# A change to a kernel

A Trainium2 kernel in Tile. Each change is traced through the code before it is run; then its result is given, and at the end why.

## The inputs

From the reference program:

~~~python
D_MODEL = 1024
BATCH = 1
SEQ = 128
DEPTH = 2
DEC_BATCH = 1
DEC_SEQ = 512
PAST_LEN = 128
GRID_W = 64
N_EVEN = (DEPTH + 1) // 2
N_ODD = DEPTH // 2
EPS = 1e-6
ROPE_BASE = 10000.0
Q_BLOCK = 128
F32 = jnp.float32
MLA_HEADS = 8
MLA_NOPE = 64
MLA_ROPE = 32
MLA_QK = MLA_NOPE + MLA_ROPE
MLA_V = 64
Q_LORA = 384
KV_LORA = 256
GDN_HEADS = 8
GDN_DK = 64
GDN_DV = 64
GDN_CONV = 3
GDN_CHUNK = 64
MLSTM_HEADS = 8
MLSTM_DK = 64
MLSTM_DV = 128
MLSTM_CHUNK = 64
D_FF = -(-8 * D_MODEL // (3 * 256)) * 256
EVEN_SIZES = (Q_LORA, KV_LORA, MLA_ROPE, GDN_HEADS * GDN_DK, GDN_HEADS * GDN_DK,
              GDN_HEADS * GDN_DV, GDN_HEADS * GDN_DV, 2 * GDN_HEADS, 2 * GDN_HEADS)
EVEN_IN = sum(EVEN_SIZES)
EVEN_MIX = MLA_HEADS * MLA_V + GDN_HEADS * GDN_DV
GDN_CONV_CH = GDN_HEADS * (2 * GDN_DK + GDN_DV)
ODD_SIZES = (MLSTM_HEADS * MLSTM_DK, MLSTM_HEADS * MLSTM_DK, MLSTM_HEADS * MLSTM_DV,
             MLSTM_HEADS * MLSTM_DV, 4 * MLSTM_HEADS)
~~~

The reference program's inputs, by name, type and shape:

~~~text
x_prompt: float32 [1, 128, 1024]
x_sample: float32 [1, 512, 1024]
c: float32 [1, 1024]
c_ctx: float32 [1024]
cache_mla_ckv: float32 [1, 1, 128, 256]
cache_mla_krope: float32 [1, 1, 128, 32]
state_gdn: float32 [1, 1, 2, 8, 64, 64]
state_mlstm_C: float32 [1, 1, 2, 8, 64, 128]
state_mlstm_n: float32 [1, 1, 2, 8, 64]
state_mlstm_m: float32 [1, 1, 2, 8]
norm_mix: float32 [2, 1024]
norm_ffn: float32 [2, 1024]
w_ada: float32 [2, 1024, 6144]
b_ada: float32 [2, 6144]
w_ffn_in: float32 [2, 1024, 5632]
w_ffn_out: float32 [2, 2816, 1024]
w_even_in: float32 [1, 1024, 2752]
w_even_out: float32 [1, 1024, 1024]
mla_q_a_norm: float32 [1, 384]
mla_kv_a_norm: float32 [1, 256]
w_mla_uq: float32 [1, 384, 768]
w_mla_ukv: float32 [1, 256, 1024]
mla_q_norm: float32 [1, 96]
mla_k_norm: float32 [1, 96]
gdn_conv: float32 [1, 3, 1536]
gdn_a_log: float32 [1, 2, 8]
gdn_dt_bias: float32 [1, 2, 8]
gdn_out_norm: float32 [1, 64]
w_odd_in: float32 [1, 1024, 3104]
w_odd_out: float32 [1, 1024, 1024]
mlstm_gate_bias: float32 [1, 4, 8]
mlstm_out_norm: float32 [1, 1024]
~~~

## The kernel

This version passes the check below. Parts that the changes do not touch are left out, as marked.

~~~python
from contextlib import ExitStack
import numpy as np
import concourse.bass as bass
import concourse.tile as tile
from concourse import mybir
F32 = mybir.dt.float32
F32R = mybir.dt.float32r
AF = mybir.ActivationFunctionType
ALU = mybir.AluOpType
AX = mybir.AxisListType
PSUM = bass.MemoryType.PSUM
DRAM = bass.MemoryType.DRAM
P = 128
DM = 1024
KD = 8
TS = 512
TP = 128
T = TS + TP
NT = 5
DFF = 2816
NF = 22
EPS = 1e-6
BIG = 1e30
# ... lines 24 to 30 stand in the diff
PARAM_COLS = {}
def _consts():
    p = np.arange(P)
    s, t = p[:, None], p[None, :]
    same = (s // 64) == (t // 64)
    t64 = np.arange(64)[None, :]
    p64 = (p % 64)[:, None]
    rows = np.arange(TS) // 64
    cols = np.arange(TS) % 64
# ... lines 40 to 46 left out
    sn = np.sin(ang).reshape(4, P, 2, 2, 8).copy()
    sn[:, :, :, 0] *= -1
    sin[:, 1:5] = sn.reshape(4, P, 32).transpose(1, 0, 2)
    groups = {
# ... lines 51 to 55 left out
        "conste": [
            ("mf", same & (s <= t)),
            ("mb", same & (s >= t)),
            ("ms", same),
            ("ch0", (s < 64) & (t >= 0)),
            ("ch1", (s >= 64) & (t >= 0)),
# ... lines 62 to 80 left out
    for gn, parts in groups.items():
        off = 0
        for n, a in parts:
            CONST_COLS[n] = (gn, off, a.shape[1])
            off += a.shape[1]
        r[gn] = np.concatenate([a.astype(np.float32) for _, a in parts], axis=1)
# ... lines 87 to 94 left out
def _prep(inp):
# ... lines 96 to 112 left out
    parts = [
        ("nmix", np.concatenate([_fm(g["norm_mix"][l]) for l in range(2)], 1)),
# ... lines 115 to 130 left out
    for n, a in parts:
        PARAM_COLS[n] = (off, a.shape[1])
        off += a.shape[1]
    d["params"] = np.concatenate(parts and [a for _, a in parts], axis=1)
# ... lines 135 to 138 left out
    cq, ckv, kr, gq, gk, gv, gz, ga, gb = np.split(we, np.cumsum([384, 256, 32, 512, 512, 512, 512, 16])[:], axis=1)
    sl = lambda a: a.reshape(DM, 2, 8)[:, :, SLOT].reshape(DM, 16)
    small = np.concatenate([kr, sl(ga), sl(gb), np.zeros((DM, 64), f)], axis=1)
# ... lines 142 to 147 left out
    q, k, v, o, gates = np.split(wo, np.cumsum([512, 512, 1024, 1024]), axis=1)
    gates = np.concatenate([gates, np.zeros((DM, 96), f)], axis=1)
# ... lines 150 to 171 left out
def _finish(r):
    y = r["yT"].reshape(P, KD, T).transpose(1, 0, 2).reshape(DM, T)
    ys = np.ascontiguousarray(y[:, :TS].T)[None]
    yp = np.ascontiguousarray(y[:, TS:].T)[None]
# ... lines 176 to 182 left out
class K:
    def __init__(s, nc, tc, I, O, es, dbg=None):
# ... lines 185 to 190 left out
        s.ps = s.pool("ps", 1, space=PSUM)
        s.pa = s.ps.tile([P, 512], F32, name="pa", tag="pa", bufs=1)
        s.plan, s.parts, s.gen = [], [], None
# ... lines 194 to 198 left out
    def pool(s, name, bufs, es=None, **kw):
        if s.flip and "space" not in kw:
            kw["side"] = "left" if kw.get("side") == "right" else "right"
        if "space" not in kw or kw["space"] == PSUM:
            kw.setdefault("reuse_waits", "tile")
        return (es or s.es).enter_context(s.tc.tile_pool(name=name, bufs=bufs, **kw))
    def load_consts(s, gn, pool):
        t = s.groups[gn] = pool.tile(list(s.I[gn].shape), F32, name=gn)
        s.nc.sync.dma_start(t, s.I[gn])
    def c(s, n):
        gn, o, w = CONST_COLS[n]
        return s.groups[gn][:, o:o + w]
    def p(s, n):
        o, w = PARAM_COLS[n]
        return s.params[:, o:o + w]
# ... lines 214 to 216 left out
    def mm(s):
        return s.ps.tile([P, 2, 512], F32, name=s.nm("mm"), tag="mm", bufs=2)
    def p1(s):
        return s.ps.tile([P, 512], F32, name=s.nm("p1"), tag="p1", bufs=3)
    def bank(s):
        s.turn = (s.turn + 1) % 5
        return (s.mm()[:, 0] if s.turn % 2 else s.p1())[:, :320]
    def t(s, pool, shape, tag, bufs, dt=F32):
        return pool.tile(shape, dt, name=s.nm(tag), tag=tag, bufs=bufs)
# ... lines 226 to 230 left out
    def cut(s, raw, hi, lo):
        s.nc.scalar.copy(hi, raw)
        s.nc.vector.tensor_sub(lo, raw, hi.bitcast(F32))
    def plain(s, key, src, shape):
        raw = s.t(s.w, shape, "wr", WR)
        s.nc.sync.dma_start(raw, src)
        yield 2
        hi, lo = s.slot(shape), s.slot(shape)
        s.cut(raw, hi, lo)
        s.parts.append((2, key, hi, lo))
    def quads(s, key, src):
        nc = s.nc
        raw = [s.t(s.w, [P, KD, P], "wr", WR) for _ in range(2)]
# ... lines 244 to 247 left out
        def comb(x, y, op, eng):
            o = tmp()
            eng.tensor_tensor(o, x, y, op=op)
            return o
        s1 = comb(a21, a22, ALU.add, nc.vector)
        s2 = comb(s1, a11, ALU.subtract, nc.gpsimd)
        s3 = comb(a11, a21, ALU.subtract, nc.gpsimd)
        s4 = comb(a12, s2, ALU.subtract, nc.gpsimd)
        for x in (a11, s1, s2, a12, s3, s4, a22):
            yield 1
# ... lines 258 to 266 stand in the diff
                s.gen = s.quads(key, src) if key[0] == "fs" else s.plain(key, src, shape)
                s.need = next(s.gen)
            if sum(p[0] for p in s.parts) + s.need > WS:
                return
            s.need = next(s.gen, None)
            if s.need is None:
                s.gen = None
    def wload(s, key):
        s.feed()
        _, k, hi, lo = s.parts.pop(0)
        assert k == key, (k, key)
        return hi, lo
    def prod(s, out, wh, wl, op, nk, n):
        for k in range(nk):
            for q, (a, p) in enumerate(((wh, 0), (wh, 1), (wl, 0))):
                s.nc.tensor.matmul(out, a[:, k, :], op(k, n, p), start=(k == 0 and q == 0), stop=(k == nk - 1 and q == 2))
    def lin(s, key, op, nk):
        wh, wl = s.wload(key)
        ps = s.mm()
        for k in range(nk):
            for q, (a, p) in enumerate(((wh, 0), (wh, 1), (wl, 0))):
# ... lines 288 to 293 stand in the diff
        for n, i in jobs:
            o = s.bank()
            s.prod(o, *ws[i], op, nk, n)
            evac(i, n, o)
            if hooks and (n, i) in hooks:
                hooks[n, i]()
    def rms(s, xs, nfeat, pool, tags=(("acc", 1), ("sq", 2))):
        nc = s.nc
        acc = s.t(pool, [P, T], *tags[0])
        for i, x in enumerate(xs):
            if i == 0:
                nc.scalar.activation(acc, x, AF.Square)
            else:
                sq = s.t(pool, [P, T], *tags[1])
                nc.scalar.activation(sq, x, AF.Square)
                nc.vector.tensor_add(acc, acc, sq)
        ps = s.p1()
        for j in range(NT):
            nc.tensor.matmul(ps[:, j:j + 1], acc[:, j * P:(j + 1) * P], s.c("ones")[:, 0:1], start=True, stop=True)
        ms = s.t(pool, [P, NT], "ms", 2)
        nc.vector.tensor_scalar(ms, ps[:, :NT], 1.0 / nfeat, EPS, op0=ALU.mult, op1=ALU.add)
        r = s.t(pool, [P, NT], "rs", 2)
        nc.gpsimd.tensor_tensor(r, ms, s.c("mhalf")[:, :NT], op=ALU.pow)
        return r
    def rb(s, r, pool, tag=("dg", 1)):
        nc = s.nc
        dg = s.t(pool, [P, NT, P], *tag)
        nc.vector.tensor_tensor(dg, s.c("ident").unsqueeze(1).to_broadcast([P, NT, P]),
                                r.unsqueeze(2).to_broadcast([P, NT, P]), op=ALU.mult)
        rb = s.mm()
        nc.tensor.matmul(rb[:, 0, :512], s.c("ones"), dg[:, 0:4, :], start=True, stop=True)
        nc.tensor.matmul(rb[:, 1, :128], s.c("ones"), dg[:, 4, :], start=True, stop=True)
        return rb
    def norm_mod(s, xs, sw, sh, hi, lo, pool, own=False):
        nc = s.nc
        rb = s.rb(s.rms(xs, DM, pool), pool, ("sq", 2) if own else ("dg", 1))
        for k in range(KD):
            t = xs[k] if own else s.t(pool, [P, T], "nt", 2)
            for i, (a, b) in enumerate(((0, TS), (TS, T))):
                nc.vector.scalar_tensor_tensor(t[:, a:b], in0=xs[k][:, a:b], scalar=sw[:, k, i:i + 1],
                                               in1=rb[:, i, :b - a], op0=ALU.mult, op1=ALU.mult)
            for i, (a, b) in enumerate(((0, TS), (TS, T))):
                nc.scalar.activation(hi[:, k, a:b], t[:, a:b], AF.Identity, bias=sh[:, k, i:i + 1])
                nc.vector.scalar_tensor_tensor(lo[:, k, a:b], in0=t[:, a:b], scalar=sh[:, k, i:i + 1],
                                               in1=hi[:, k, a:b].bitcast(F32), op0=ALU.add, op1=ALU.subtract)
    def split(s, full, hi, lo):
        s.nc.scalar.copy(hi, full)
        s.nc.vector.tensor_sub(lo, full, hi.bitcast(F32))
    def ada_init(s):
        nc = s.nc
        cs = s.t(s.base, [P, KD, 32], "cond", 1)
        nc.sync.dma_start(cs, s.I["cond"])
        s.cs = cs
        nc.scalar.activation(s.cs, cs, AF.Silu)
        s.ada = [s.t(s.base, [P, 48, 2], f"ada{l}", 1) for l in range(2)]
# ... lines 349 to 361 stand in the diff
                nc.sync.dma_start(w.rearrange("p (j n) -> p j n", j=2),
# ... lines 363 to 368 stand in the diff
                                 start=(k == 0), stop=(k == KD - 1))
            if k < KD - 1:
# ... lines 371 to 377 stand in the diff
            for j in range(2):
                k0 = j * 8 + b * 4 if b < 2 else b * 8 + j * 4
                ba = s.p("bada")[:, l * 48 + k0:l * 48 + k0 + 4].rearrange("p (g i) -> p g i", i=2)
                nc.vector.tensor_tensor(
                    s.ada[l][:, k0:k0 + 4, :].rearrange("p (g i) r -> p g i r", i=2),
                    tr[:, 2 * j:2 * j + 2], ba.unsqueeze(3).to_broadcast([P, 2, 2, 2]), op=ALU.add)
    def vec(s, l, j):
        return s.ada[l][:, j * 8:(j + 1) * 8, :]
    def scale_w(s, l, j, w):
        r = s.t(s.base, [P, 8, 2], f"sw{l}_{j}", 1)
        s.nc.vector.scalar_tensor_tensor(r, in0=s.vec(l, j), scalar=1.0, in1=w.unsqueeze(2).to_broadcast([P, 8, 2]),
                                         op0=ALU.add, op1=ALU.mult)
        return r
# ... lines 391 to 394 left out
    def tail(s, keys, op, nk, X, gate, norm=None):
        G = 3 if norm else 0
        for o, key in enumerate(keys[:KD - G]):
            ps = s.lin(key, op, nk)
            for n in range(2):
                s.resid(X[:, o, :], ps[:, n], gate, o, n)
                if norm:
                    norm.sq(o, n)
        if not norm:
            return
        def evac(i, n, ps):
            s.resid(X[:, KD - G + i, :], ps, gate, KD - G + i, n)
            norm.sq(KD - G + i, n)
        s.halves(keys[KD - G:], op, nk, evac, {(1, 0): lambda: norm.stats(0), (1, 1): lambda: norm.apply(0)})
    def ffn(s, l, X, norm, ef, nxt=None):
# ... lines 410 to 413 left out
        with ExitStack() as es:
            g2 = s.vec(l, 5)
# ... lines 416 to 422 left out
            def up(f):
                h_, l_ = s.t(ap, [P, T], "ah", 7, F32R), s.t(ap, [P, T], "al", 7, F32R)
                s.split(vs.pop(f), h_, l_)
                ah.append(h_)
                al.append(l_)
# ... lines 428 to 435 left out
            def block(f):
# ... lines 437 to 440 left out
                add = lambda eng, o, x, y: eng.tensor_tensor(o, x, y, op=ALU.add)
                def mul(b):
                    out = s.bank()
                    s.prod(out, *s.wload(key), lambda k, n, p: norm.F[b][:, p, k, :], 4, 0)
                    return out
                p1, p5, u1, u2, c22, c21 = (tmp(x) for x in ("p1", "p5", "u1", "u2", "c22", "c21"))
                nc.scalar.copy(p1, mul("B11"))
                nc.scalar.copy(p5, mul("T1"))
                add(nc.vector, u1, mul("T2"), p1)
                add(nc.vector, a0, mul("B21"), p1)
# ... lines 451 to 460 left out
            for (f0, nf) in FFG:
# ... lines 462 to 465 left out
                for f in range(1 if f0 == 0 else f0, f0 + nf):
# ... lines 467 to 469 left out
                    if f not in vs:
                        pg = s.lin(("fi", l, f, 0), op, KD)
                        nc.scalar.activation(n2(val(f)), pg[:, :, :320], AF.Silu)
# ... lines 473 to 482 left out
def operand(hi, lo):
    return lambda k, n, p: (hi, lo)[p][:, k, 320 * n:320 * n + 320]
HALF = {0: ((0, 0, 320),), 1: ((0, 320, TS), (1, TS, T))}
class Norm:
# ... lines 487 to 490 left out
    def init(s, pool):
        s.hi = s.k.t(pool, [P, KD, T], "hi", 1, F32R)
        s.lo = s.k.t(pool, [P, KD, T], "lo", 1, F32R)
        s.op = operand(s.hi, s.lo)
    def sq(s, o, n):
# ... lines 496 to 504 left out
    def stats(s, n):
        k, nc = s.k, s.k.nc
        ps = k.p1()
        for j, a in enumerate((0, 128, 192)):
            nc.tensor.matmul(ps[:, j:j + 1], s.acc[n][:, a:a + P], k.c("ones")[:, 0:1], start=True, stop=True)
        ms = k.t(s.b, [P, 3], "nms", 2)
        nc.vector.tensor_scalar(ms, ps[:, :3], 1.0 / DM, EPS, op0=ALU.mult, op1=ALU.add)
        s.r = k.t(s.b, [P, 3], "nrs", 2)
        nc.gpsimd.tensor_tensor(s.r, ms, k.c("mhalf")[:, :3], op=ALU.pow)
    def apply(s, n):
# ... lines 515 to 520 left out
        rb = k.p1()
        nc.tensor.matmul(rb[:, :320], k.c("ones"), dg, start=True, stop=True)
        s.rb = rb
        s.put(n)
    def scaled(s, o, n):
        k = s.k
        t = k.t(s.b, [P, 320], "nsq", 2)
        for i, a, b in HALF[n]:
            k.nc.vector.scalar_tensor_tensor(t[:, a - 320 * n:b - 320 * n], in0=s.X[:, o, a:b], scalar=s.sw[:, o, i:i + 1],
                                             in1=s.rb[:, a - 320 * n:b - 320 * n], op0=ALU.mult, op1=ALU.mult)
        return t
    def put(s, n):
        nc = s.k.nc
        for o in range(KD):
            t = s.scaled(o, n)
            for i, a, b in HALF[n]:
                tt = t[:, a - 320 * n:b - 320 * n]
                nc.scalar.activation(s.hi[:, o, a:b], tt, AF.Identity, bias=s.sh[:, o, i:i + 1])
                nc.vector.scalar_tensor_tensor(s.lo[:, o, a:b], in0=tt, scalar=s.sh[:, o, i:i + 1],
                                               in1=s.hi[:, o, a:b].bitcast(F32), op0=ALU.add, op1=ALU.subtract)
class NormF(Norm):
# ... lines 542 to 544 left out
    def op(s, k, n, p):
        i, j = k // 4, k % 4
        return s.b12[j][:, p] if (i, n) == (0, 1) else s.F[f"B{i + 1}{n + 1}"][:, p, j, :]
    def put(s, n):
        k, nc = s.k, s.k.nc
        def full(o, b_):
            t = s.scaled(o, n)
# ... lines 552 to 554 left out
        if n == 0:
            for o in range(KD):
                full(o, s.b0[:, o, :])
                F = s.F["B11" if o < 4 else "B21"]
                k.split(s.b0[:, o, :], F[:, 0, o % 4, :], F[:, 1, o % 4, :])
# ... lines 560 to 562 left out
        for j in range(4):
            b = pair()
            full(j, b[:, 0])
            s.b12.append(k.t(s.ap, [P, T], "al", 7, F32R).rearrange("p (i t) -> p i t", i=2))
            k.split(b[:, 0], s.b12[j][:, 0], s.b12[j][:, 1])
            full(j + 4, b[:, 1])
            k.split(b[:, 1], s.F["B22"][:, 0, j, :], s.F["B22"][:, 1, j, :])
            u, v = pair(), pair()
            tt = nc.gpsimd.tensor_tensor
            tt(u[:, 0], b[:, 0], s.b0[:, j, :], op=ALU.subtract)
            tt(u[:, 1], b[:, 1], u[:, 0], op=ALU.subtract)
            tt(v[:, 0], b[:, 1], b[:, 0], op=ALU.subtract)
            tt(v[:, 1], s.b0[:, j + 4, :], u[:, 1], op=ALU.subtract)
            for x, nm in ((u[:, 0], "T1"), (u[:, 1], "T2"), (v[:, 0], "T3"), (v[:, 1], "T4")):
                k.split(x, s.F[nm][:, 0, j, :], s.F[nm][:, 1, j, :])
EVEN_ORDER = [0] + list(range(6, 14)) + [1, 2, 3, 4, 5] + list(range(14, 22)) + ["uq", "ukv"]
def plan(I):
    r = []
    for u in EVEN_ORDER:
# ... lines 582 to 585 left out
        else:
            r.append((("even", u), I["w_even"][u], [P, KD, P]))
# ... lines 588 to 598 left out
def body(nc, tc, I, O, dbg=None):
    with ExitStack() as es:
# ... lines 601 to 606 left out
        def nxt():
            return Norm(s, X, s.scale_w(1, 1, s.p("nmix")[:, 8:16]), s.vec(1, 0), s.pool("oh", 1, x1, side="right"), s.pool("ow", 1, xw, side="right"))
# ... lines 609 to 613 left out
def even_mixer(s):
# ... lines 615 to 621 left out
    with ExitStack() as es:
# ... lines 623 to 626 left out
        EGL = s.t(bp, [P, 2, 2, NT, 4], "EGL", 1)
        rq = s.t(bp, [P, NT, 8], "rq", 1)
        g = s.t(bp, [P, 2, NT, 8], "g", 1)
        gc = s.t(bp, [P, 2, NT, 8], "gc", 1)
        b2 = s.t(bp, [P, 2, NT, 8], "b2", 1)
        Bp = s.pool("ebg", 1, es)
        Bg = [s.t(Bp, [P, 32, 64], f"B{i}", 1) for i in range(3)]
        eh = es.enter_context(ExitStack())
        hp = s.pool("eh", 1, eh, side="right")
        hi = s.t(hp, [P, KD, T], "hi", 1, F32R)
# ... lines 637 to 653 stand in the diff
            for n in ("qnr", "knr"):
                cw = s.t(bp, [P, 6, 32], "cw" + n, 1)
                sw = s.t(bp, [P, 6, 2, 2, 8], "sw" + n, 1)
                w = s.p(n)
                nc.gpsimd.tensor_tensor(cw, cosv, w.unsqueeze(1).to_broadcast([P, 6, 32]), op=ALU.mult)
                wv = w.rearrange("p (a b i) -> p a b i", a=2, b=2)
# ... lines 660 to 672 stand in the diff
        sh4 = [P, 2, NT, 8]
        v4 = lambda a: a.rearrange("p t (d s) -> p d t s", d=2)
        pb = lambda n: s.p(n).rearrange("p (d s) -> p d s", d=2).unsqueeze(2).to_broadcast(sh4)
        fl = lambda a: a.rearrange("p d t s -> p (d t s)")
        f2 = lambda a: a.rearrange("p t s -> p (t s)")
        with ExitStack() as ec:
            cp = s.pool("ec", 1, ec)
            pads = [s.t(cp, [P, 643], f"pad{i}", 1) for i in range(2)]
            for p_ in pads:
                nc.gpsimd.memset(p_[:, 0:1], 0.0)
                nc.gpsimd.memset(p_[:, 513:514], 0.0)
                nc.gpsimd.memset(p_[:, 642:643], 0.0)
# ... lines 685 to 691 stand in the diff
            nc.vector.tensor_copy(sm, pt[:, :320].rearrange("p (t k) -> p t k", t=NT))
            nc.sync.dma_start(O["nkr"], sm[:, 4, 0:32])
            x = s.t(cp, sh4, "gx", 1)
            nc.vector.tensor_tensor(x, v4(sm[:, :, 32:48]), pb("dtb"), op=ALU.add)
            sp = softplus(s, cp, x, sh4)
            nA = s.t(cp, [P, 2, 8], "nA", 1)
            nc.scalar.activation(nA, s.p("alog").rearrange("p (d s) -> p d s", d=2), AF.Exp)
            nc.vector.tensor_scalar_mul(nA, nA, -1.0)
            nc.vector.tensor_tensor(g, sp, nA.unsqueeze(2).to_broadcast(sh4), op=ALU.mult)
# ... lines 701 to 733 stand in the diff
                for j in (1, 2):
                    nc.vector.scalar_tensor_tensor(y, in0=pad[:, j:j + 641], scalar=cw[:, ch * 3 + j:ch * 3 + j + 1],
                                                   in1=y, op0=ALU.mult, op1=ALU.add)
                th = s.t(cp, [P, 641], "th", 1)
                nc.scalar.activation(th, y, AF.Tanh, scale=0.5)
# ... lines 739 to 742 left out
                for a0, b0, o0 in ((0, TS, 0), (513, 641, TS)):
                    nc.vector.scalar_tensor_tensor(dst[:, o0:o0 + b0 - a0], in0=th[:, a0:b0], scalar=1.0,
                                                   in1=y[:, a0:b0], op0=ALU.add, op1=ALU.mult)
                if kind != "v":
                    sq = s.t(cp, [P, 641], "th", 1)[:, :T]
                    nc.scalar.activation(sq, dst, AF.Square)
                def post():
                    if kind != "v":
                        if b == 0:
                            pS[kind] = s.p1()
                        pv = pS[kind][:, :40].rearrange("p (t a b) -> p t a b", t=NT, a=2)
                        for t in range(NT):
                            nc.tensor.matmul(pv[:, t, :, b], sq[:, t * P:(t + 1) * P], c("sel"), start=True, stop=True)
                    if kind == "q":
                        return
                    fac = (ed if kind == "k" else vm).rearrange("p d t (a b) -> p d t a b", a=2)[..., b]
                    pt = [s.p1(), s.p1()]
                    o = s.t(cp, [P, NT, 2, 2, 64], "vk", 2)
                    for t in range(NT):
                        nc.tensor.transpose(pt[t // 4][:, (t % 4) * P:(t % 4) * P + P], dst[:, t * P:(t + 1) * P], c("ident"))
                    for d in range(2):
                        nc.vector.tensor_tensor(o[:, 0:4, d], pt[0].rearrange("p (t a e) -> p t a e", t=4, a=2),
                                                fac[:, d, 0:4].unsqueeze(3).to_broadcast([P, 4, 2, 64]), op=ALU.mult)
                    nc.vector.tensor_tensor(o[:, 4], pt[1][:, :P].rearrange("p (a e) -> p a e", a=2).unsqueeze(1).to_broadcast([P, 2, 2, 64]),
# ... lines 767 to 772 left out
            def chunk(t, d_):
                kq = [s.p1(), s.p1()]
# ... lines 775 to 781 left out
                for d in range(2):
# ... lines 783 to 785 left out
                    pG = s.p1()
                    nc.tensor.matmul(pG, c("ms"), Gr.rearrange("p s t -> p (s t)"), start=True, stop=True)
                    D = s.t(d_, e8, "D", 2)
                    nc.vector.tensor_tensor(D, pG.rearrange("p (s t) -> p s t", s=8), gc[:, d, t, :].unsqueeze(2).to_broadcast(e8), op=ALU.subtract)
                    E1 = s.t(d_, e8, "E1", 2)
                    nc.scalar.activation(E1, D, AF.Relu, scale=-1.0)
                    nc.scalar.activation(E1, E1, AF.Exp, scale=-1.0)
                    if d == 0:
                        nc.scalar.activation(D, D, AF.Relu)
                        nc.scalar.activation(D, D, AF.Exp, scale=-1.0)
# ... lines 796 to 798 left out
                    mb = s.t(d_, e8, "mb", 1)
                    nc.gpsimd.tensor_tensor(mb, b2[:, d, t, :].unsqueeze(2).to_broadcast(e8), c("ml64").unsqueeze(1).to_broadcast(e8), op=ALU.mult)
                    nc.vector.tensor_tensor(mb, mb, E2, op=ALU.mult)
# ... lines 802 to 804 left out
                    for a in range(2):
                        nc.vector.tensor_tensor(sl(em)[:, a], kqv[a][:, :, 0, :], sl(em)[:, a], op=ALU.mult)
                        nc.vector.tensor_tensor(sl(bd)[:, a], kqv[a][:, :, 1, :], sl(mb)[:, a], op=ALU.mult)
# ... lines 808 to 812 left out
            def k_done():
# ... lines 814 to 817 left out
                nc.vector.tensor_tensor(K3[:, 0, 0], b2[:, 0], egc[:, 0], op=ALU.mult)
                nc.vector.tensor_copy(K3[:, 0, 1], egc[:, 1])
# ... lines 820 to 826 left out
            def latent(u, x):
                ps = col(u)
                nc.scalar.copy(x.rearrange("p (n c) -> p n c", n=2), ps[:, :, :320])
            def normed(xs, r, wn):
                rb = s.rb(r, cp, ("th", 1))
                for k, x in enumerate(xs):
                    for i, (a, b) in enumerate(((0, TS), (TS, T))):
                        nc.vector.scalar_tensor_tensor(x[:, a:b], in0=x[:, a:b], scalar=s.p(wn)[:, k:k + 1],
                                                       in1=rb[:, i, :b - a], op0=ALU.mult, op1=ALU.mult)
# ... lines 836 to 841 left out
                nc.sync.dma_start(gzd[u], o)
            xx = s.t(xp, [P, 5, T], "xx", 1)
            xq, xk = [xx[:, k, :] for k in range(3)], [xx[:, 3 + k, :] for k in range(2)]
            ltags = (("y", 2), ("th", 1))
# ... lines 846 to 851 stand in the diff
                    k_done()
                post = nxt
            with ExitStack() as e1:
                d_ = s.pool("ed1", 1, e1, side="right")
# ... lines 856 to 864 left out
                rq_ = s.rms(xq, 384, cp, ltags)
# ... lines 866 to 870 left out
            rk_ = s.rms(xk, 256, cp, ltags)
# ... lines 872 to 874 left out
            for k in range(2):
                nc.sync.dma_start(O["nckv"][:, k, :], xk[k][:, TS:])
# ... lines 877 to 900 left out
        def delta():
# ... lines 902 to 904 left out
            for i, t in enumerate((4, 1, 2, 0, 3)):
                o, sq = free[2 * (i % 2):2 * (i % 2) + 2]
                for hf in range(2):
                    r = slice(64 * hf, 64 * hf + 64)
                    sf, sb = (2 * t + hf, 7 - 2 * t - hf) if t < 4 else (8 + hf, 9 - hf)
                    nc.vector.tensor_add(o[r], US[sf][r], US[sb][r])
                nc.scalar.activation(sq, o, AF.Square)
                red = s.t(fp, [P, 8], "red", 2)
                nc.vector.tensor_reduce(out=red, in_=sq.rearrange("p (s d) -> p s d", s=8), axis=AX.X, op=ALU.add)
# ... lines 914 to 918 left out
                nc.vector.tensor_tensor(sq.rearrange("p (b a d) -> p a b d", a=2, b=4), o.rearrange("p (a b d) -> p a b d", a=2, b=4),
# ... lines 920 to 923 left out
                def post(t=t, on=sq):
                    tok = slice(t * P, t * P + P)
                    pt = s.p1()
                    for b in range(4):
                        nc.tensor.transpose(pt[:, b * P:(b + 1) * P], on[:, b * P:(b + 1) * P], c("ident"))
                    for b in range(4):
                        nc.vector.scalar_tensor_tensor(z[b][:, tok], in0=pt[:, b * P:(b + 1) * P], scalar=won, in1=z[b][:, tok],
# ... lines 931 to 933 left out
        def rest():
            yield from steps
            yield from delta()
        with ExitStack() as em:
            expand = mla_expand(s, s.pool("ma", 1, em, side="right"), xq, xk, tabs, sm, qTd, kTd, vt)
            with ExitStack() as ez:
                run(solved(s, s.pool("ez", 1, ez), X01, X2, Bg, put), expand, 0, 1)
            ev.close()
            fp = s.pool("eo", 1, es)
            f2 = s.t(fp, [P, NT, 8], "f2", 1)
            nc.vector.tensor_tensor(f2, rq, rq, op=ALU.mult)
# ... lines 945 to 957 stand in the diff
        nc.sync.dma_start(X, I["xT"])
        ox = ExitStack()
        op = s.pool("eop", 1, ox, side="right")
        hi = s.t(op, [P, KD, T], "hi", 1, F32R)
        lo = s.t(op, [P, KD, T], "lo", 1, F32R)
        for b in range(4):
            n5 = lambda x: x.rearrange("p (t k) -> p t k", t=NT)
            s.split(At[:, :, b * P:(b + 1) * P], n5(hi[:, b, :]), n5(lo[:, b, :]))
        for b in range(4):
            s.split(z[b], hi[:, 4 + b, :], lo[:, 4 + b, :])
        es.close()
        e0 = ExitStack()
        s.flip = False
        norm = NormF(s, X, s.scale_w(0, 4, s.p("nffn")[:, 0:8]), s.vec(0, 3), s.pool("f0", 1, e0, side="right"),
                     s.pool("fw0", 1, e0, side="right"))
# ... lines 973 to 983 stand in the diff
    nc = s.nc
    n = int(np.prod(shape[1:]))
    fl = x.rearrange("p d t s -> p (d t s)") if len(shape) == 4 else x
    T_ = lambda tag: s.t(pool, [P, n], tag, 1)
    z, w, u, q = T_("spz"), T_("spw"), T_("spu"), T_("spq")
    nc.vector.scalar_tensor_tensor(z, in0=fl, scalar=-1.0, in1=fl, op0=ALU.mult, op1=ALU.min)
    nc.scalar.activation(z, z, AF.Exp)
# ... lines 991 to 998 left out
    nc.vector.tensor_scalar(z, fl, 0.0, None, op0=ALU.max)
    nc.vector.scalar_tensor_tensor(z, in0=q, scalar=2.0, in1=z, op0=ALU.mult, op1=ALU.add)
    return z.rearrange("p (d t s) -> p d t s", d=shape[1], t=shape[2]) if len(shape) == 4 else z
def solve(s, pool, Bg):
# ... lines 1003 to 1018 left out
    for j in range(31):
# ... lines 1020 to 1023 left out
        last = nc.gpsimd.tensor_tensor(X2[:, j + 1:, :m], X2[:, j + 1:, :m], tv, op=ALU.subtract)
    for j in range(31):
# ... lines 1026 to 1029 left out
        nc.vector.tensor_tensor(X[:, :, j + 1:, :m], X[:, :, j + 1:, :m], tv, op=ALU.subtract)
    return X, X2, last
def solved(s, pool, X, X2, Bg, put):
# ... lines 1033 to 1036 left out
    nc.vector.tensor_tensor(X, X, low.unsqueeze(1).to_broadcast([P, 2, 32, 32]), op=ALU.mult)
    Rs = [X[:, 0], X[:, 1], X2]
    for g in (0, 1, 2):
# ... lines 1040 to 1045 left out
        Zp = s.mm()
# ... lines 1047 to 1057 left out
        Fp = s.mm()
        Fv = Fp.rearrange("p a (n c) -> p (a n) c", c=32)
        for n0, n1, d in ranges:
# ... lines 1061 to 1070 left out
            for hf in range(2):
                if d == 0:
                    r = slice(64 * hf, 64 * hf + 32)
                    nc.scalar.copy(TT[r, n0:n1, 32:64], Fv[r, n0:n1, :])
                else:
                    r = slice(64 * hf + 32, 64 * hf + 64)
                    nc.scalar.copy(TT[r, n0:n1, 0:32], Fv[r, n0:n1, :])
# ... lines 1078 to 1081 left out
def scan(s, pool, qk, SM, EGL, scr, US):
# ... lines 1083 to 1088 left out
    for st in order:
# ... lines 1090 to 1094 left out
        first = st in (0, 8)
# ... lines 1096 to 1106 left out
        if not last:
            Sn = s.t(pool, [P, 2, 4, 64], f"S{seq}", 2)
            if not zero:
                for d, t, hf in dirs:
                    nc.gpsimd.tensor_tensor(Sn[:, d], St[:, d], EGL[:, hf, d, t, :].unsqueeze(2).to_broadcast([P, 4, 64]), op=ALU.mult)
        for g in range(2):
# ... lines 1113 to 1116 left out
            A = s.mm()
# ... lines 1118 to 1120 left out
            if not zero:
# ... lines 1122 to 1129 left out
                nc.vector.tensor_tensor(gv(r), gj, gv(r), op=ALU.subtract)
# ... lines 1131 to 1143 left out
            if not last:
# ... lines 1145 to 1151 left out
                for d, _, hf in dirs:
# ... lines 1153 to 1172 left out
def mla_expand(s, ap, xq, xk, tabs, sm, qTd, kTd, vt):
    nc, I, O, c = s.nc, s.I, s.O, s.c
    later = []
    def parts(xs, extra):
        nk = len(xs)
        hi = s.t(ap, [P, nk, T + extra], "mhi", 1, F32R)
        lo = s.t(ap, [P, nk, T + extra], "mlo", 1, F32R)
        for k in range(nk):
            s.split(xs[k], hi[:, k, extra:], lo[:, k, extra:])
        return hi, lo
    def tokmm(hi, lo, t, ws, nk, n):
        ps = [s.p1(), s.p1()]
        for k in range(nk):
            for i, (a, j) in enumerate(((hi, 0), (lo, 0), (hi, 1))):
# ... lines 1187 to 1190 left out
    def emit_T(src, t, dst, wi):
        st = s.t(ap, [96, 8, P], "st", 2)
        for g in range(2):
            pt = s.p1()
            for h in range(4):
                nc.tensor.transpose(pt[:96, h * P:(h + 1) * P], src[:, 4 * g + h, :], c("ident"))
            nc.scalar.mul(st[:, 4 * g:4 * g + 4, :], pt[:96].rearrange("p (h k) -> p h k", h=4), s.p("wqk")[:96, wi:wi + 1])
        nc.sync.dma_start(dst[:, :, t, :], st)
    def after(*x):
        later.append(x)
        if len(later) > 2:
            emit_T(*later.pop(0))
    mh = lambda n: c("mhalf")[:, :n]
    hi, lo = parts(xq, 0)
    ws = [s.wload(("uq", k)) for k in range(3)]
    cw, sw = tabs["qnr"]
    for t in range(NT):
        ps = tokmm(hi, lo, t, ws, 3, 384)
        qt = s.t(ap, [P, 8, 96], "qkt", 3)
        for h in range(2):
            nc.scalar.copy(qt[:, 4 * h:4 * h + 4, :].rearrange("p h d -> p (h d)"), ps[h][:, :384])
        sq = s.t(ap, [P, 8, 96], "msq", 1)
        nc.scalar.activation(sq, qt, AF.Square)
        red = s.t(ap, [P, 8], "redq", 2)
        nc.vector.tensor_reduce(out=red, in_=sq, axis=AX.X, op=ALU.add)
# ... lines 1216 to 1218 left out
        nc.vector.tensor_tensor(qt, qt, r.unsqueeze(2).to_broadcast([P, 8, 96]), op=ALU.mult)
# ... lines 1220 to 1248 left out
    hi, lo = parts(xk, P)
    s.split(cc, hi[:, :, :P], lo[:, :, :P])
    ws = [s.wload(("ukv", k)) for k in range(2)]
    for t in range(6):
        pk, pv = tokmm(hi, lo, t, ws, 2, 512)
        kt = s.t(ap, [P, 8, 96], "qkt", 3)
        nc.scalar.copy(kt[:, :, 0:64], pk.rearrange("p (h d) -> p h d", h=8))
        nc.scalar.copy(vt[:, t, :], pv)
        sq = s.t(ap, [P, 8, 96], "msq", 1)
        nc.scalar.activation(sq[:, :, :64], kt[:, :, 0:64], AF.Square)
        red = s.t(ap, [P, 8], "redq", 2)
        nc.vector.tensor_reduce(out=red, in_=sq[:, :, :64], axis=AX.X, op=ALU.add)
# ... lines 1261 to 1272 left out
def mla_heads(s, hp, qTd, kTd, vt, At):
# ... lines 1274 to 1280 left out
    def turn(b, ts):
        pt = s.p1()
        for i, t in enumerate(ts):
            nc.tensor.transpose(pt[:, i * P:(i + 1) * P], At[:, t, b * P:(b + 1) * P], c("ident"))
        n = len(ts)
        nc.scalar.copy(At[:, ts[0]:ts[0] + n, b * P:(b + 1) * P], pt[:, :n * P].rearrange("p (t k) -> p t k", t=n))
    for g in range(2):
# ... lines 1288 to 1290 left out
        s3 = s.p1().rearrange("p (h k) -> p h k", h=4)
# ... lines 1292 to 1296 left out
        nc.vector.tensor_tensor(p_, s3, mx.unsqueeze(2).to_broadcast(e4), op=ALU.subtract)
        nc.scalar.activation(p_, p_, AF.Exp, scale=scale)
# ... lines 1299 to 1301 left out
        pt = s.p1()
        for h in range(4):
            nc.tensor.transpose(pt[:, h * P:(h + 1) * P], p_[:, h, :], c("ident"))
        pT = s.t(hp, [P, 5, P], "pT", 3)
        nc.scalar.copy(pT[:, :4, :], pt.rearrange("p (h k) -> p h k", h=4))
# ... lines 1307 to 1314 left out
    for h in range(8):
# ... lines 1316 to 1320 left out
        sx = (s.p1() if h % 2 or s.steps else s.pa).rearrange("p (t k) -> p t k", t=4)
# ... lines 1322 to 1325 left out
        for t in range(4):
            sa = s.mm()[:, 0] if (4 * h + t) % 3 == 2 else s.p1()
# ... lines 1328 to 1332 left out
            for i, (src, a0, b0) in enumerate(((sx[:, t, :], 512, 640), (sa, 0, 512))):
                nc.scalar.activation(p_[:, a0:b0], src, AF.Exp, bias=mx, scale=scale, accum_out=sum_[:, i, t:t + 1])
# ... lines 1335 to 1338 left out
            nc.scalar.copy(pT[:, 4, :], sx[:, t, :])
            nc.scalar.copy(pT[:, 0:4, :], sa.rearrange("p (j q) -> p j q", j=4))
# ... lines 1341 to 1351 left out
def odd_mixer(s, X, norm, x1, xw):
# ... lines 1353 to 1356 left out
    fl = lambda a: a.rearrange("p d t s -> p (d t s)")
# ... lines 1358 to 1361 left out
    with ExitStack() as es:
# ... lines 1363 to 1367 left out
        xs = {}
        def col(u):
            return s.lin(("odd", u), norm.op, KD)
        with ExitStack() as ec:
# ... lines 1372 to 1375 left out
            def evac(i, n, ps):
                r = slice(n * 320, n * 320 + 320)
                if i == 0:
                    nc.scalar.copy(gT[:, r], ps[:32])
# ... lines 1380 to 1386 left out
            W = [[Wa[:, t, d] for d in range(2)] for t in range(NT)]
            ws, en, mp, ml = (s.t(bp, sh4, n, 1) for n in ("ws", "en", "mp", "ml"))
# ... lines 1389 to 1403 left out
            def gates0():
                pt = s.p1()
                for t in range(NT):
                    nc.tensor.transpose(pt[:, t * 32:t * 32 + 32], gT[:, t * P:(t + 1) * P], c("ident")[:32, :32])
                nc.vector.tensor_tensor(gt, pt[:, :160].rearrange("p (t k) -> p t k", t=NT),
# ... lines 1409 to 1414 left out
            def gates1():
                lf = g["lf"]
                pb = s.p1()
                nc.tensor.matmul(pb[:, 0:40], c("uf"), lf[:, 0], start=True, stop=True)
                nc.tensor.matmul(pb[:, 40:80], c("ub"), lf[:, 1], start=True, stop=True)
                nc.tensor.matmul(pb[:, 80:160], c("ones"), fl(lf), start=True, stop=True)
                nc.vector.tensor_copy(fl(b), pb[:, :80])
                nc.vector.tensor_copy(fl(tot), pb[:, 80:160])
                nc.vector.tensor_tensor(cc, v4(gt[:, :, 0:16]), b, op=ALU.subtract)
            def gates2():
                pr = s.p1()
# ... lines 1426 to 1433 left out
            def gates3():
                pm = s.p1()
# ... lines 1436 to 1438 left out
                nc.vector.tensor_copy(fl(cm), pm[:, :80])
                nc.vector.tensor_copy(fl(cl), pm[:, 80:160])
# ... lines 1441 to 1457 left out
                nc.vector.tensor_tensor(ea, mp, M, op=ALU.subtract)
                nc.scalar.activation(ea, ea, AF.Exp)
            def gates4():
                pw = s.p1()
                for i, src in enumerate((cm[:, 0], cm[:, 1], ea[:, 0], ea[:, 1])):
# ... lines 1463 to 1469 left out
                nc.vector.tensor_tensor(en, b, cm, op=ALU.add)
                nc.scalar.activation(en, en, AF.Exp, scale=-1.0)
                nc.vector.tensor_tensor(ws, cc, ml, op=ALU.subtract)
                nc.scalar.activation(ws, ws, AF.Exp)
                dec = s.t(cp, sh4, "dec", 1)
                nc.vector.tensor_tensor(dec, mp, ml, op=ALU.subtract)
                nc.scalar.activation(dec, dec, AF.Exp)
# ... lines 1477 to 1479 left out
            def weights(t):
                for d in range(2):
                    e = W[t][d]
                    nc.vector.tensor_tensor(e, e, c("bigf" if d == 0 else "bigb").unsqueeze(1).to_broadcast(e8), op=ALU.add)
                    nc.vector.tensor_tensor(e, cc[:, d, t, :].unsqueeze(2).to_broadcast(e8), e, op=ALU.subtract)
                    nc.scalar.activation(e, e, AF.Exp)
            def scores(t):
                tok = slice(t * P, t * P + P)
                kq = s.mm()
# ... lines 1489 to 1495 left out
                pt = s.p1()
                for b_ in range(4):
                    nc.tensor.transpose(pt[:, b_ * P:(b_ + 1) * P], kF[b_][:, tok], c("ident"))
                nc.scalar.copy(kt[:, t], pt.rearrange("p (h e) -> p h e", h=8))
# ... lines 1500 to 1511 left out
            def v_post(h, vF):
                pt = s.mm().rearrange("p n c -> p (n c)")
# ... lines 1514 to 1592 left out
        def final(t):
            h_, sq = W[t]
# ... lines 1595 to 1673 left out
~~~

## The check

Each version is built for the chip and then run in the instruction-level simulator with its race detector on. The run must end, and the outputs must be finite and agree with the reference within bounds. A version can fail by a data race, a semaphore race, a deadlock, NaN or inf, wrong values, a read of memory that it has not written, or a refusal by the build. The simulator fills memory that was never written with NaN and refuses most reads of bytes that still belong to an earlier tile. Tile gives a tile its slot at its first write; tiles of one tag take their slots in the order in which the code first writes them, while other ready work may be reordered; a deadlock over slots is found when the kernel is built.

## Change 1, to the kernel above

~~~diff
--- before.py
+++ after.py
@@ -24,7 +24,7 @@
 H = 8
 WR = 3
 WS = 6
-ADA_EVEN = 80
+ADA = 4
 FFG = [(0, 6), (6, 6), (12, 5), (17, 5)]
 FPLAIN = 2
 CONST_COLS = {}
@@ -258,9 +258,11 @@
             w = s.slot([P, 2, 4, P])
             s.cut(x, w[:, 0], w[:, 1])
             s.parts.append((1, key, w[:, 0], w[:, 1]))
-    def feed(s):
+    def feed(s, ahead=True):
         while True:
             if s.gen is None:
+                if not ahead and len(s.parts) == WR:
+                    return
                 if not s.plan or (s.plan[0][0][0] == "fs" and s.sp is None):
                     return
                 key, src, shape = s.plan.pop(0)
@@ -288,6 +290,11 @@
                 for n in range(2):
                     s.nc.tensor.matmul(ps[:, n, :320], a[:, k, :], op(k, n, p), start=(k == 0 and q == 0), stop=(k == nk - 1 and q == 2))
         return ps
+    def part(s, w, ps, op, ks):
+        for k in ks:
+            for q, (a, p) in enumerate(((w[0], 0), (w[0], 1), (w[1], 0))):
+                for n in range(2):
+                    s.nc.tensor.matmul(ps[n][:, :320], a[:, k, :], op(k, n, p), start=(k == 0 and q == 0), stop=(k == KD - 1 and q == 2))
     def halves(s, keys, op, nk, evac, hooks=None):
         ws = [s.wload(k) for k in keys]
         jobs = [(n, i) for n in range(2) for i in range(len(keys))]
@@ -349,13 +356,12 @@
         s.sw = {}
     def ada_start(s):
         s.steps = [(l, b, k) for l in range(2) for b in range(6) for k in range(KD)]
-        pass
-    def ada_step(s, n=1):
+        s.loads, s.aw, s.done = list(s.steps), [], []
+    def ada_load(s, n):
         nc = s.nc
-        for _ in range(n):
-            if not s.steps:
-                return
-            l, b, k = s.steps.pop(0)
+        while s.loads and n:
+            n -= 1
+            l, b, k = s.loads.pop(0)
             w = s.t(*s.wa)
             src = s.I["w_ada"][l, k]
             if b < 2:
@@ -363,6 +369,16 @@
                                   src[:, :2048].rearrange("p (j n) -> p j n", j=2)[:, :, b * 512:(b + 1) * 512])
             else:
                 nc.sync.dma_start(w, src[:, b * 1024:(b + 1) * 1024])
+            s.aw.append(w)
+    def ada_step(s, n=1):
+        nc = s.nc
+        for _ in range(n):
+            if not s.steps:
+                return
+            if not s.aw:
+                s.ada_load(1)
+            l, b, k = s.steps.pop(0)
+            w = s.aw.pop(0)
             ps = s.pa
             for g in range(4):
                 nc.tensor.matmul(ps[32 * g:32 * g + 32, :256], s.cs[:, k, :], w[:, g * 256:(g + 1) * 256],
@@ -371,7 +387,17 @@
                 continue
             sb = s.t(s.base, [P, 256], "asb", 1)
             nc.vector.tensor_copy(sb, ps[:, :256])
-            pt = s.pa
+            s.done.append((l, b, sb))
+    def ada_more(s):
+        if s.aw:
+            s.ada_done()
+            s.ada_step(1)
+        s.ada_load(2 - len(s.aw))
+    def ada_done(s):
+        nc = s.nc
+        while s.done:
+            l, b, sb = s.done.pop(0)
+            pt = s.p1()
             for i in range(2):
                 nc.tensor.transpose(pt[:, i * P:(i + 1) * P], sb[:, i * P:(i + 1) * P], s.c("ident"))
             tr = pt[:, :256].rearrange("p (i g s) -> p g i s", i=2, g=4)[:, :, :, 0:2]
@@ -637,17 +663,45 @@
         lo = s.t(hp, [P, KD, T], "lo", 1, F32R)
         op_ = operand(hi, lo)
         with ExitStack() as en:
-            s.wa = s.pool("wa", 1, en), [P, 1024], "wa", 5
+            s.wa = s.pool("wa", 1, en), [P, 1024], "wa", 8
             np_ = s.pool("en", 1, en)
             xs = []
             for k in range(KD):
                 x = s.t(np_, [P, T], f"x{k}", 1)
                 nc.sync.dma_start(x, I["xT"][:, k, :])
                 xs.append(x)
+            s.ada_load(8)
+            s.feed(False)
+            s.ada_load(8)
             s.load_consts("conste", bp)
             s.load_consts("rot", np_)
-            s.ada_step(16)
-            s.feed()
+            rb = s.rb(s.rms(xs, DM, np_), np_, ("sq", 2))
+            def scaled(k0, k1):
+                for x in xs[k0:k1]:
+                    for i, (a, b) in enumerate(((0, TS), (TS, T))):
+                        nc.vector.tensor_tensor(x[:, a:b], x[:, a:b], rb[:, i, :b - a], op=ALU.mult)
+            scaled(0, 4)
+            s.ada_step(8)
+            s.ada_done()
+            swm, shm = s.t(np_, [P, 8, 2], "swm", 1), s.vec(0, 0)
+            def modulated(k0, k1):
+                nc.vector.scalar_tensor_tensor(swm[:, k0:k1], in0=s.vec(0, 1)[:, k0:k1], scalar=1.0,
+                                               in1=s.p("nmix")[:, k0:k1].unsqueeze(2).to_broadcast([P, k1 - k0, 2]), op0=ALU.add, op1=ALU.mult)
+                for k in range(k0, k1):
+                    eng = nc.gpsimd if k % 2 else nc.vector
+                    for i, (a, b) in enumerate(((0, TS), (TS, T))):
+                        eng.tensor_scalar(xs[k][:, a:b], xs[k][:, a:b], swm[:, k, i:i + 1], shm[:, k, i:i + 1], op0=ALU.mult, op1=ALU.add)
+                    s.split(xs[k], hi[:, k, :], lo[:, k, :])
+            modulated(0, 4)
+            scaled(4, 8)
+            first = {}
+            for u in EVEN_ORDER[:3]:
+                m = s.mm() if len(first) < 2 else None
+                first[u] = s.wload(("even", u)), [m[:, 0], m[:, 1]] if m is not None else [s.p1(), s.p1()]
+                s.part(*first[u], op_, range(4))
+                s.ada_step(4)
+                s.ada_done()
+            modulated(4, 8)
             tabs = {}
             cosv = c("cos").rearrange("p (t k) -> p t k", t=6)
             sinv = c("sin").rearrange("p (t a b i) -> p t a b i", t=6, a=2, b=2)
@@ -660,13 +714,16 @@
                 for b in range(2):
                     nc.gpsimd.tensor_tensor(sw[:, :, :, b, :], sinv[:, :, :, b, :], wv[:, :, 1 - b, :].unsqueeze(1).to_broadcast([P, 6, 2, 8]), op=ALU.mult)
                 tabs[n] = (cw, sw)
-            s.norm_mod(xs, s.scale_w(0, 1, s.p("nmix")[:, 0:8]), s.vec(0, 0), hi, lo, np_, own=True)
         s.wa = s.w, [P, 1024], "wr", WR
         xp = s.pool("emx", 1, es)
         ev = es.enter_context(ExitStack())
         vp = s.pool("evx", 1, ev)
         def col(u):
-            s.ada_step(4 if u else 0)
+            if u in first:
+                s.part(*first[u], op_, range(4, KD))
+                return first[u][1]
+            s.ada_done()
+            s.ada_step(ADA)
             return s.lin(("even", u), op_, KD)
         def put(kind, t, d, src):
             nc.sync.dma_start(scr[:, t, d, kind, :], src)
@@ -685,7 +742,8 @@
             nc.gpsimd.memset(Bg[2][:, 16:32, :], 0.0)
             ps = col(0)
             smT = s.t(cp, [P, 641], "y", 2)[:64, :T]
-            nc.scalar.copy(smT.rearrange("p (n c) -> p n c", n=2), ps[:64, :, :320])
+            for n in range(2):
+                nc.scalar.copy(smT[:, n * 320:n * 320 + 320], ps[n][:64, :320])
             pt = s.p1()
             for t in range(NT):
                 nc.tensor.transpose(pt[:, t * 64:t * 64 + 64], smT[:, t * P:(t + 1) * P], c("ident")[:64, :64])
@@ -701,33 +759,36 @@
             bt = s.t(cp, sh4, "bt", 1)
             nc.scalar.activation(bt, v4(sm[:, :, 48:64]), AF.Tanh, scale=0.5)
             nc.vector.tensor_scalar(bt, bt, 1.0, 0.5, op0=ALU.add, op1=ALU.mult)
-            pg = s.p1()
-            nc.tensor.matmul(pg[:, 0:40], c("mf"), g[:, 0], start=True, stop=True)
-            nc.tensor.matmul(pg[:, 40:80], c("mb"), g[:, 1], start=True, stop=True)
-            nc.tensor.matmul(pg[:, 80:160], c("ms"), fl(g), start=True, stop=True)
-            nc.tensor.matmul(pg[:, 160:240], c("ch0"), fl(g), start=True, stop=True)
-            nc.tensor.matmul(pg[:, 240:320], c("ch1"), fl(g), start=True, stop=True)
-            nc.vector.tensor_copy(fl(gc), pg[:, 0:80])
             K3 = s.t(cp, [P, 3, 2, NT, 8], "K3", 1)
             egc = K3[:, 2]
-            nc.scalar.activation(fl(egc), pg[:, 0:80], AF.Exp)
             ed = s.t(cp, sh4, "ed", 1)
-            nc.vector.tensor_tensor(fl(ed), pg[:, 80:160], fl(gc), op=ALU.subtract)
-            nc.scalar.activation(ed, ed, AF.Exp)
-            eA = s.t(cp, [P, 20, 2, 4], "eA", 1)
-            nc.scalar.activation(eA.rearrange("p x a b -> p (x a b)"), pg[:, 160:320], AF.Exp)
-            EGf = EGL.rearrange("p c d t b -> p (c d t) b")
-            for a in range(2):
-                nc.vector.tensor_copy(EGf[64 * a:64 * a + 64], eA[64 * a:64 * a + 64, :, a, :])
+            def decays():
+                pg = s.p1()
+                nc.tensor.matmul(pg[:, 0:40], c("mf"), g[:, 0], start=True, stop=True)
+                nc.tensor.matmul(pg[:, 40:80], c("mb"), g[:, 1], start=True, stop=True)
+                nc.tensor.matmul(pg[:, 80:160], c("ms"), fl(g), start=True, stop=True)
+                nc.tensor.matmul(pg[:, 160:240], c("ch0"), fl(g), start=True, stop=True)
+                nc.tensor.matmul(pg[:, 240:320], c("ch1"), fl(g), start=True, stop=True)
+                nc.vector.tensor_copy(fl(gc), pg[:, 0:80])
+                nc.scalar.activation(fl(egc), pg[:, 0:80], AF.Exp)
+                nc.vector.tensor_tensor(fl(ed), pg[:, 80:160], fl(gc), op=ALU.subtract)
+                nc.scalar.activation(ed, ed, AF.Exp)
+                eA = s.t(cp, [P, 20, 2, 4], "eA", 1)
+                nc.scalar.activation(eA.rearrange("p x a b -> p (x a b)"), pg[:, 160:320], AF.Exp)
+                EGf = EGL.rearrange("p c d t b -> p (c d t) b")
+                for a in range(2):
+                    nc.vector.tensor_copy(EGf[64 * a:64 * a + 64], eA[64 * a:64 * a + 64, :, a, :])
             pS = {}
             def kqv_col(u):
                 ps = col(6 + u)
+                if u > 1:
+                    ps = ps[:, 0], ps[:, 1]
                 kind, b = ("k", "q", "v")[u // 4], u % 4
                 ch = {"k": 4, "q": 0, "v": 8}[kind] + b
                 pad = pads[u % 2]
-                nc.scalar.copy(pad[:, 1:321], ps[:, 0, :320])
-                nc.scalar.copy(pad[:, 321:513], ps[:, 1, 0:192])
-                nc.scalar.copy(pad[:, 514:642], ps[:, 1, 192:320])
+                nc.scalar.copy(pad[:, 1:321], ps[0][:, :320])
+                nc.scalar.copy(pad[:, 321:513], ps[1][:, 0:192])
+                nc.scalar.copy(pad[:, 514:642], ps[1][:, 192:320])
                 cw = s.p("conv")
                 y = s.t(cp, [P, 641], "y", 2)
                 nc.scalar.mul(y, pad[:, 0:641], cw[:, ch * 3:ch * 3 + 1])
@@ -846,6 +907,8 @@
             post = None
             for u in range(8):
                 nxt = kqv_col(u)
+                if u == 1:
+                    decays()
                 if post:
                     post()
                 if u == 4:
@@ -945,13 +1008,16 @@
             won = s.t(fp, [P, 1], "won", 1)
             nc.vector.tensor_scalar_mul(won, s.p("gon"), 0.5)
             steps = scan(s, s.pool("ef", 1, es), qk, SM, EGL, scr, US)
-            run(expand, steps, 1, 1)
+            run(expand, steps, 2, 1, s.ada_more)
         heads = mla_heads(s, s.pool("mh", 1, et, side="right"), qTd, kTd, vt, At)
         more = rest()
-        run(heads, more, 2, 1)
+        run(heads, more, 3, 2, s.ada_more)
         for _ in more:
             pass
-        s.ada_step(96)
+        while s.steps:
+            s.ada_step(4)
+            s.ada_done()
+        s.ada_done()
         et.close()
         s.xp = s.pool("x", 1, s.es, side="right")
         X = s.t(s.xp, [P, KD, T], "x", 1)
@@ -973,11 +1039,13 @@
         s.tail([("eout", o) for o in range(KD)], operand(hi, lo), KD, X, s.vec(0, 2), norm)
         ox.close()
     return X, norm, e0
-def run(a, b, na, nb):
+def run(a, b, na, nb, also=None):
     while True:
         for _ in range(na or 1):
             if next(a, None) is None:
                 return
+            if also:
+                also()
         for _ in range(nb):
             next(b, None)
 def softplus(s, pool, x, shape):
~~~

### Trace

**Step 1. The hunks in order.**
- `ADA = 4` replaces `ADA_EVEN`.
- `feed` gains `ahead`, touching tags `wr` and the weight slots.
- `part` issues a K range of a product into two banks.
- The ada code splits into `ada_load`, `ada_step`, `ada_more` and `ada_done`. The transposes move from `s.pa` to a `p1` bank, and `asb` stays at bufs 1.
- In `en`, tag `wa` grows from 5 to 8. The norm is written out as `scaled` and `modulated`, and columns 0, 6 and 7 start early.
- `col` finishes these, and `col(0)` and `kqv_col` index bank pairs.
- `decays()` is deferred to u == 1.
- `run` gets `also` and new ratios, and a drain loop stands before `et.close()`.
- `scale_w(0, 1, ...)`'s call is gone.

**Step 2. Do the ada queues stay aligned?** `s.loads` and `s.steps` are the same list of 2*6*8 = 96. `ada_load(8)` twice gives `aw` 16 tiles, (0,0,0..7) and (0,1,0..7). `ada_step(8)` pops the first eight. The three `ada_step(4)` calls pop twelve more; after eight of them `aw` is empty and `s.ada_load(1)` serves each of the last four. At the end of `en`, 20 are loaded and 20 used, so no `wa` tile outlives its pool. Each pop pairs the same (l, b, k).

**Step 3. Sixteen loads into eight slots: a cycle?** The ninth load's DMA needs the release of tile 1, whose reader is the first ada matmul, emitted later. That matmul needs `s.cs`, tile 1 and `s.pa`. None of these depends on tiles 9 to 16, nor on `conste`. The RMS matmuls before it need the `xs` tiles and `ones`, which do not depend on the waiting loads. The dependency graph has no cycle, and ready work may pass the waiting loads.

**Step 4. Are the modulation vectors written before use?** Block b = 0 fills `k0 = j * 8 + b * 4` = 0 and 8: shift 0..3 and scale 0..3. `ada_step(8)` and `ada_done()` precede `modulated(0, 4)`, which reads exactly those. Block b = 1 fills 4..7 and 12..15. It completes at step 16, in the pass for u = 6, and that pass's `ada_done()` evaluates it. `modulated(4, 8)` follows the loop. `swm` is written in the matching half each time, so no unwritten byte is read.

**Step 5. `asb` has one buffer; can two copies be pending?** A block ends every eight steps. `col` calls `ada_done()` before `ada_step(4)`, and `ada_more` drains before its step. At most one entry waits, and the next `k == 0` matmul on `s.pa` follows the tensor_copy in tracked order. This closes.

**Step 6. Accumulation bits.** The Trainium skill's PSUM page says a start clears the whole bank over the quadrants written. `part` starts at `k == 0 and q == 0` in each of two separate banks and stops at `k == KD - 1`. The ada matmuls between use `s.pa`, with the four groups in four quadrants. `ada_done` now transposes into its own `p1`, so nothing clears an open group of columns 0, 6 or 7.

**Step 7. PSUM slots.** `mm` 2*2 + `p1` 3 + `pa` 1 = 8 banks. `rb` holds one `mm`; u = 0 takes the other; u = 6 needs the slot of `rb`. The last reader of `rb` is `scaled(4, 8)`, emitted before the loop and needing only x and `rb`. u = 7 holds two `p1`. The `ada_done` at u = 6 took its `p1` earlier, and the one at u = 7 finds `s.done` empty at step 20. `pt = s.p1()` after `col(0)` takes the third. `decays` asks for `pg` after `kqv_col(1)` has evacuated its pair. Each holder's reader is free of the waiter.

**Step 8. Weight slots.** `feed(False)` leaves three parts A, B, C (6 units). `wload` A loads raw D. `wload` B cuts D and loads raw E. `wload` C cuts E and loads raw F. With six unit slots (`slot` is left out), D would wait on A, whose last reads stand in `col(0)`. Those reads need `hi`/`lo` rows 4..7 from `modulated(4, 8)`, whose Activation copies are ready work and do not depend on D. `halves` also takes three weights before its products, and its `norm.apply(0)` hook emits Activation work between. Afterwards `col(8)` puts ada tiles on `wr`: slots come free as D and E are cut, and those matmuls need only `cs` and `w`. F's cut needs C, finished in `col(7)`. No cycle appears.

**Step 9. Operands of the new arithmetic.** `tensor_tensor(x, x, rb)` on VectorE has one PSUM input, which is legal. GpSimd's `tensor_scalar` takes x, `swm` and `shm`, all fp32 in SBUF; the PSUM operand never reaches it. The value (x*r)*((1+scale)*w)+shift equals the former one, and `split` makes `lo` as x minus hi. `rms` reads x before the in-place write, tracked on the same tile.

**Step 10. Shapes after `col`.** For u in `first` the result is a two-element list; `col(0)` reads `ps[n][:64, :320]`. For kqv u = 0, 1 the list is used directly, and from 2 on `ps[:, 0], ps[:, 1]` splits the `mm` tile. The remaining columns come from `lin`.

**Step 11. Does a reader of `ed`, `gc` or `egc` precede `decays()`?** The post for u = 0 runs at u = 1 after `decays()`. `k_done` and `chunk` come later. Since `post` looks up `ed` when called, its order is write then read.

**Step 12. Later ada work.** 22 - 3 = 19 columns at 4 steps give 76, and 20 + 76 = 96. So the steps end with the columns. `ada_more` then finds no `aw` and no loads. `mla_heads` may use `s.pa` because the last copy to `sb` is tracked before it. The last block's vectors come from the final `s.ada_done()`, before the gate and FFN vectors are taken.

**Step 13. Ratios.** `run` still returns on the end of `a`; leftover scan steps pass to `rest()`, which `run(heads, more, 3, 2, s.ada_more)` advances, and `for _ in more` drains what is left. `ef` lives in `es`, beyond `em`. The scan can overlap heads, sharing `mm`; what is held across their yields is left out. In the printed lines neither generator's product readers depend on the other's tiles.

**Step 14. Space.** `wa` adds 3 * 4 KiB in `en`, before `emx`, `evx` and `ec` open. The total cannot be formed from the printed lines.

**Step 15. Weighing.** No certain fault was found. Residual risks are space in `en` and the unseen generator yields. The riskiest new access is the late half of columns 0, 6 and 7, with weights held past the D and E cuts. It is closed by `modulated(4, 8)` depending on neither cut. The forecast is a pass.

Verdict before the run: it passes the check (chance of passing: 82 in 100).

### Result

The version passed the check.

## Why change 1 passed

A near version read memory that it had not written, or went out of bounds:

~~~text
RuntimeError: Attempt to read data for sbuf tensor ada13_75 (id: 10) accessed memory that's uninitialized
~~~

From that version to this one:

~~~diff
--- before.py
+++ after.py
@@ -1018,4 +1018,5 @@
             s.ada_step(4)
             s.ada_done()
+        s.ada_done()
         et.close()
         s.xp = s.pool("x", 1, s.es, side="right")
~~~

The easiest place to break was the split of `ada_step`. Before, the eighth step of a block (four matmuls for the last `k`) was followed in the same call by the transposes and the add into `s.ada[l]`. Now, after the copy to `sb`, it only does `s.done.append((l, b, sb))`, and a later `ada_done` writes the vectors.

The steps run out exactly: 8 + 3·4 = 20 inside `en`, then 19 remaining columns at `ADA = 4` give 76, together 96. In the last column `col` calls `s.ada_done()` before `s.ada_step(ADA)`, so block (1, 5) is left in `s.done`. `ada_more` drains and steps only `if s.aw`, and `aw` and `s.loads` are empty. `while s.steps:` makes no trip, so the `ada_done` in its body is never reached.

The near version had nothing after that loop. Columns 40 to 47 of `s.ada[1]` (`k0` = 5·8 + j·4), which are `s.vec(1, 5)`, stayed unwritten. Its message names `ada13_75`, likely the `ada1` tile, as read uninitialized; the reader is not named. The added `s.ada_done()` after the loop is the only differing line, and it removes the fault. The deciding rule comes from the code, with the message confirming it: a block's vectors exist only once `ada_done` has popped it.

The trace in hindsight. The forecast was right. Step 12 decided it: 20 + 76 = 96 steps, empty `aw` and loads in `ada_more`, and "The last block's vectors come from the final `s.ada_done()`". It did not add that the loop makes no trip, which is why that line is indispensable. Step 8 rested on the left-out `slot`, step 13 on left-out yields, step 14 on a total that cannot be formed, and step 12 on all 19 columns passing through `col`. The near message shows only that no steps remained at the loop: with steps remaining there, the loop's own `ada_done` would have drained the block. The pass settles the space, slot-deadlock and overlap doubts for the build and simulator; on a chip they are not run.

To carry over. When a computation is split into a step that queues a result and a later call that writes it, count the steps to the end and check that the queue is emptied after the last one, even when the draining loop is guarded by a different list and makes no trip.
